# A change to a kernel

A Trainium2 kernel in raw Bass. Each change is traced through the code before it is run; then its result is given, and at the end why.

## The inputs

From the reference program:

~~~python
D_MODEL = 1024
BATCH = 1
SEQ = 512
DEPTH = 1
D_MIX = D_MODEL
M_HEADS = 4
M_DH = D_MODEL // 8
M_WIDTH = M_HEADS * M_DH
CONV_W = 4
CHUNK = 64
A_HEADS = 8
A_DH = D_MODEL // 16
A_WIDTH = A_HEADS * A_DH
IDX_HEADS = 8
IDX_DH = 64
TOPK_MAX = 256
Q_BLOCK = 128
P_HEADS = 8
N_KEYS = 128
N_EXPERTS = N_KEYS * N_KEYS
P_DK = 128
P_TOPK = 16
P_TOK_BLOCK = 128
EPS = 1e-6
_COL_SIZES = (M_WIDTH, M_WIDTH, M_WIDTH, M_WIDTH, M_HEADS, M_HEADS,
              A_WIDTH, A_DH, A_DH, IDX_HEADS * IDX_DH, IDX_DH, IDX_HEADS)
D_IN = 4 * M_WIDTH + 2 * M_HEADS + A_WIDTH + 2 * A_DH + IDX_HEADS * IDX_DH + IDX_DH + IDX_HEADS
F_GATE_OFFSET = 4 * M_WIDTH + M_HEADS
kernel_name = "hymba_mlstm_dsa_peer_block"
_drawn_inputs = setup_inputs
def setup_inputs(seed: int = 0) -> dict:
    key = jax.random.key(seed)
    ks = jax.random.split(key, 20)
    f32 = jnp.float32
    D = D_MODEL
    nrm = lambda k, s: jax.random.normal(k, s, f32)
    x = nrm(ks[0], (BATCH, SEQ, D))
    c = nrm(ks[1], (BATCH, D))
    w_ada = nrm(ks[2], (DEPTH, D, 6 * D)) * (0.5 * D ** -0.5)
    b_ada = nrm(ks[3], (DEPTH, 6 * D)) * 0.02
    norm1_g = 1.0 + 0.02 * nrm(ks[4], (DEPTH, D))
    w_in = nrm(ks[5], (DEPTH, D, D_IN)) * D ** -0.5
    f_bias = jnp.linspace(3.0, 6.0, M_HEADS, dtype=f32)
    b_in = (0.02 * nrm(ks[6], (DEPTH, D_IN))).at[:, F_GATE_OFFSET:F_GATE_OFFSET + M_HEADS].add(f_bias)
    conv_qk = nrm(ks[7], (DEPTH, CONV_W, 2 * M_WIDTH)) * CONV_W ** -0.5
    out_norm_m = 1.0 + 0.02 * nrm(ks[8], (DEPTH, M_WIDTH))
    out_norm_a = 1.0 + 0.02 * nrm(ks[9], (DEPTH, A_WIDTH))
    w_out = nrm(ks[10], (DEPTH, D_MIX, D)) * D_MIX ** -0.5
    norm2_g = 1.0 + 0.02 * nrm(ks[11], (DEPTH, D))
    w_peer_q = nrm(ks[12], (DEPTH, D, P_HEADS * P_DK)) * D ** -0.5
    peer_sub_keys = nrm(ks[13], (DEPTH, P_HEADS, 2, N_KEYS, P_DK // 2)) * (P_DK // 2) ** -0.5
    peer_u = nrm(ks[14], (DEPTH, N_EXPERTS, D)) * D ** -0.5
    peer_v = nrm(ks[15], (DEPTH, N_EXPERTS, D)) * P_HEADS ** -0.5
    final_g = 1.0 + 0.02 * nrm(ks[16], (D,))
    return {"x": x, "c": c, "w_ada": w_ada, "b_ada": b_ada, "norm1_g": norm1_g,
            "w_in": w_in, "b_in": b_in, "conv_qk": conv_qk, "out_norm_m": out_norm_m,
            "out_norm_a": out_norm_a, "w_out": w_out, "norm2_g": norm2_g,
            "w_peer_q": w_peer_q, "peer_sub_keys": peer_sub_keys, "peer_u": peer_u,
            "peer_v": peer_v, "final_g": final_g}
def setup_inputs(seed=0):
    import zlib
    import numpy as np
    out = dict(_drawn_inputs(seed))
    spreads = {}
    factors = {'norm1_g': 4.634,
     'out_norm_m': 79.053,
     'out_norm_a': 49.317,
     'norm2_g': 25.204,
     'final_g': 26.175}
    for name, (base, spread) in spreads.items():
        noise = np.random.default_rng([zlib.crc32(name.encode()), seed]).standard_normal(out[name].shape)
        drawn = base * np.exp(spread * noise) if base else spread * noise
        out[name] = __import__('jax').numpy.asarray(drawn.astype(out[name].dtype))
    for name, factor in factors.items():
        out[name] = (out[name] * factor).astype(out[name].dtype)
    return out
~~~

## The kernel

This version passes the check below. Parts that the changes do not touch are left out, as marked.

~~~python
import concourse.bass as bass
from concourse import mybir
from contextlib import ExitStack
D = 1024
T = 512
P = 128
KB = D // P
NT = T // P
CONV_W = 4
M_HEADS, M_DH = 4, 128
A_HEADS, A_DH = 8, 64
IDX_HEADS = 8
N_SEL = 128
P_HEADS, N_KEYS, P_TOPK = 8, 128, 16
EPS = 1e-6
Z_IQ, Z_IK, Z_MISC, Z_MQ, Z_MK, Z_AQ, Z_AK, Z_MV, Z_MO = 0, 4, 5, 6, 10, 14, 18, 19, 23
Z_TILES = 27
Z_HEAD = 6
ADA_HEAD, ADA_CHUNKS = 8, 24
MISC_MI, MISC_IW, MISC_MF, MISC_AV = 0, 8, 32, 64
C_C, C_BADA, C_N1, C_BIN, C_CONV = 0, 8, 56, 64, 91
C_OUTN, C_N2, C_FG, C_END = 123, 131, 139, 147
GROUPS = 4
GI = N_KEYS // GROUPS
UNIT = 512
RAW_SLOTS, SPLIT_SLOTS = 4, 2
ZU, OU, QU, EU = 2 * Z_TILES, 2 * KB, 2 * KB, 2 * GI
UNITS = ZU + OU + QU + 2 * GROUPS * EU
GT = 8
NEG, TAKEN = -1e30, -3e30
def stream_order():
    order = [("z", 0, ZU), ("o", 0, OU), ("q", 0, QU), ("u", 0, EU), ("u", 1, EU)]
    for g in range(GROUPS - 2):
        order += [("v", g, EU), ("u", g + 2, EU)]
    order += [("v", GROUPS - 2, EU), ("v", GROUPS - 1, EU)]
    first, at = {}, 0
    for name, g, n in order:
        first[name, g] = at
        at += n
    return order, first
class Steps:
    def __init__(self, eng, sem):
        self.eng, self.sem, self.n, self.turn, self.skipped = eng, sem, 0, None, 0
    def did(self, ins):
        ins.then_inc(self.sem, 1)
        self.n += 1
    def settle(self, back=0):
        n = self.n - back
        self.eng.wait_ge(self.sem, n if self.turn is None else self.turn + (n - self.skipped))
    def do(self, ins):
        self.did(ins)
        self.settle()
    def loop(self, start, end, per):
        return _StepLoop(self, start, end, per)
class Rounds(Steps):
    def turn_over(self):
        self.settle()
        self.eng.sem_clear(self.sem)
        self.n = 0
class _StepLoop:
    def __init__(self, steps, start, end, per):
        self.s, self.start, self.end, self.per = steps, start, end, per
    def __enter__(self):
        self.ctx = self.s.eng.Fori(self.start, self.end)
        i = self.ctx.__enter__()
        self.before = self.s.n
        self.s.turn, self.s.skipped = i * self.per, self.start * self.per
        return i
    def __exit__(self, *error):
        assert error[0] or self.s.n - self.before == self.per, (self.s.n - self.before, self.per)
        self.s.turn = None
        self.s.n = self.before + self.per * (self.end - self.start)
        return self.ctx.__exit__(*error)
def build_layer(nc, x_t, cols_in, wada_in, stream_in, keys_in, out):
    fp32, fp32r, u32, bf16 = mybir.dt.float32, mybir.dt.float32r, mybir.dt.uint32, mybir.dt.bfloat16
    ALU, ACT, AX = mybir.AluOpType, mybir.ActivationFunctionType, mybir.AxisListType
    ds = bass.ds
    ORDER, FIRST = stream_order()
    x2_dram = nc.dram_tensor("x2_dram", [P, KB, T], fp32, kind="Internal").ap()
    part_dram = nc.dram_tensor("part_dram", [GROUPS - 1, KB, P, T], fp32, kind="Internal").ap()
    BASE = 16512
    def at(name, shape, offset, dt=fp32):
        size = 2 if dt == bf16 else 4
        for n in shape[1:]:
            size *= n
        assert BASE + offset + size <= 229344, (name, offset, size)
        return nc.alloc_sbuf_tensor_at(name, shape, dt, offset=BASE + offset)
# ... lines 88 to 109 left out
    iota = at("iota", [P, N_KEYS], C0 + 864)
    ones = at("ones", [P, P], C0 + 1376)
    ident = at("ident", [P, P], C0 + 1888)
    silu_c = at("silu_c", [P, KB], C0 + 2400)
    key_rep = at("key_rep", [P, N_KEYS, GT], C0 + 2432, bf16)
    def fa(name, shape, offset, dt=fp32):
        return at(name, shape, 4 * offset, dt)
    def fb(name, shape, offset, dt=fp32):
        return at(name, shape, B0 + 4 * offset, dt)
    x = fa("x", [P, KB, T], 0)
    z = fa("z", [P, Z_TILES, T], 4096)
    ada_w0 = fa("ada_w0", [P, ADA_HEAD, KB, 256], 16384)
    ada_w = fa("ada_w", [P, 3, KB, 256], 17920)
    qk = fa("qk", [P, 2 * M_HEADS, T], 24064)
    mask = fa("mask", [P, 1280], 28160)
    score = fa("score", [P, 1152], 29440)
    misc_t = fa("misc_t", [P, NT, P], 30592)
    relu = fa("relu", [P, 2, T], 31104)
    emm = fa("emm", [P, NT, M_HEADS], 32128)
    wcol = fa("wcol", [P, NT, M_HEADS], 32144)
    den = fa("den", [P, NT, M_HEADS], 32160)
    hrs = fa("hrs", [P, NT, M_HEADS], 32176)
    best8 = fb("best8", [P, 3 * 8], 6144)
    s_max = fa("s_max", [P, 2], 32200)
    s_sum = fa("s_sum", [P, 2], 32208)
    s_neg = fa("s_neg", [P, 2], 32216)
    o_rs = fa("o_rs", [P, A_HEADS], 32224)
    v_aug = fa("v_aug", [P, NT, M_HEADS, M_DH + 1], 17920)
    num = fa("num", [P, NT, M_HEADS, M_DH + 1], 17920 + 2064)
    decay = fa("decay", [P, 1280], 17920 + 4128)
    hm = fa("hm", [P, NT, M_HEADS, M_DH], 4096 + T * Z_MQ)
    hm2 = fa("hm2", [P, NT, M_HEADS, M_DH], 4096 + T * Z_MK)
    h_tmp = fa("h_tmp", [P, KB, T], 4096)
    rstd = fa("rstd", [P, T], 4096 + T * KB)
    sq = fa("sq", [P, KB, T], 4096 + T * (KB + 1))
    prob = fb("prob", [P, 2, T], 0)
    prob_t = fb("prob_t", [P, 2, NT, P], 1024)
    att = fb("att", [P, A_HEADS, A_DH], 2048)
    att2 = fb("att2", [P, A_HEADS, A_DH], 2560)
    rows = fb("rows", [P, 5, T], 3072)
    R_LF, R_B, R_W, R_MX, R_M = range(5)
    sel = fb("sel", [P, M_HEADS, P], 5632)
    q_t = fa("q_t", [P, P_HEADS, T], 4096)
    s12 = fa("s12", [P, NT * P_HEADS, 2, N_KEYS], 16384)
# ... lines 154 to 168 left out
    bank = [nc.alloc_psum_tensor(f"bank{i}", [P, 512], fp32) for i in range(8)]
    ctx = ExitStack()
    with ctx:
        names = {}
        def S(name):
            if name not in names:
                names[name] = ctx.enter_context(nc.semaphore(name))
            return names[name]
        raw_ready = [S(f"raw_ready{i}") for i in range(RAW_SLOTS)]
        block = ctx.enter_context(nc.Block())
        tile_bank = bank[0:2]
        gate_bank = bank[2:4]
        sum_bank = bank[4:8]
        V_TR = Z_MV + 3
        TILE0 = {("z", 0): 0, ("o", 0): Z_TILES, ("q", 0): Z_TILES + KB}
        for g in range(GROUPS):
            TILE0["u", g] = Z_TILES + 2 * KB + g * GI
        @block.sync
        def _(sp):
            sp.wait_ge(S("x_in"), 16)
            for c in range(ADA_HEAD):
                sp.dma_start(ada_w0[:, c, :, :], wada_in[c]).then_inc(S(f"ada_head{c}"), 16)
            for n in range(RAW_SLOTS):
                sp.dma_start(raw[:, n, :], stream_in[n]).then_inc(raw_ready[n], 16)
            def refill(n, slot):
                sp.wait_ge(S("w_split"), n - (RAW_SLOTS - 1))
                src = stream_in[n] if isinstance(n, int) else stream_in[ds(n, 1), :, :].rearrange("a p f -> (a p) f")
                sp.dma_start(raw[:, slot, :], src).then_inc(raw_ready[slot], 16)
            def refills(first, end):
                turns = (end - first) // RAW_SLOTS
                if turns:
                    with sp.Fori(0, turns) as i:
                        for s in range(RAW_SLOTS):
                            refill(i * RAW_SLOTS + (first + s), (first + s) % RAW_SLOTS)
                for n in range(first + turns * RAW_SLOTS, end):
                    refill(n, n % RAW_SLOTS)
# ... lines 205 to 225 left out
            refills(at + 4 * KB, UNITS)
        def coef_lows(eng, own, subtract, g, other=None, halfway=(), beside=None):
            first, buf = FIRST["v", g], (g % 2) * GI
            def clow(k, s, i1):
                eng.wait_ge(S(f"c_high{g}"), k + 1)
                src = coef[:, i1, :] if isinstance(i1, int) else coef[:, ds(i1, 1), :]
                subtract(c_lo[:, s % SPLIT_SLOTS, :], src, c_hi[:, s % SPLIT_SLOTS, :].bitcast(fp32), ALU.subtract
                         ).then_inc(S(f"c_split{g}"), 1)
# ... lines 234 to 257 left out
        def _(pool):
# ... lines 259 to 271 left out
            def norm_low(n):
                for k in range(KB):
                    pool.wait_ge(S("h_high"), KB * n + k + 1)
                    pool.tensor_tensor(hs_lo[:, k, :], h_tmp[:, k, :], hs_hi[:, k, :].bitcast(fp32), ALU.subtract
                                       ).then_inc(S("h_low"), 1)
            def low(n, slot):
                pool.wait_ge(S("w_high"), n + 1)
                pool.tensor_tensor(w_lo[:, slot % SPLIT_SLOTS, :], raw[:, slot % RAW_SLOTS, :],
                                   w_hi[:, slot % SPLIT_SLOTS, :].bitcast(fp32), ALU.subtract).then_inc(S("w_split"), 1)
            def lows(first, count):
                with pool.Fori(0, count // 4) as i:
                    for u in range(4):
                        low(i * 4 + (first + u), first + u)
                for n in range(first + count // 4 * 4, first + count):
                    low(n, n)
# ... lines 287 to 308 left out
            for g in range(GROUPS):
# ... lines 310 to 312 left out
                elif g < GROUPS - 1:
                    lows(first + 2, EU)
                else:
                    lows(first + 2, EU - 4)
                    low(UNITS - 2, UNITS - 2)
# ... lines 318 to 321 left out
        def _(act):
            own = Steps(act, S("act_own"))
            A = act.activation
            act.dma_start(cols[:, :], cols_in).then_inc(S("cols_in"), 16)
            act.dma_start(x[:, :, :], x_t).then_inc(S("x_in"), 16)
            def ada_load(c):
                act.wait_ge(S("ada_used"), max(c - 2, ADA_HEAD))
                act.dma_start(ada_w[:, c % 3, :, :], wada_in[c]).then_inc(S(f"ada_in{c % 3}"), 16)
            act.wait_ge(S("cols_in"), 16)
            A(silu_c[:, :], cols[:, C_C:C_C + KB], ACT.Silu).then_inc(S("c_silu"), 1)
            act.wait_ge(S("x_in"), 16)
            for k in range(KB):
                A(sq[:, k, :], x[:, k, :], ACT.Square).then_inc(S("x_sq"), 1)
            act.sem_inc(S("tile_out"), 2)
            def high_at(i, slot, free=True):
                if free:
                    act.wait_ge(S("unit_done"), i * 4 + (slot - 1) if i is not None else slot - 1)
                full = 16 * (slot // RAW_SLOTS + 1)
                act.wait_ge(raw_ready[slot % RAW_SLOTS], i * 16 + full if i is not None else full)
                A(w_hi[:, slot % SPLIT_SLOTS, :], raw[:, slot % RAW_SLOTS, :], ACT.Copy).then_inc(S("w_high"), 1)
            def norm_high(n):
                act.wait_ge(S("mean_ready"), n + 1)
                A(rstd[:, :], rstd[:, :], ACT.Sqrt).then_inc(S("root_ready"), 1)
                for k in range(KB):
                    act.wait_ge(S("h_ready"), KB * n + k + 1)
                    A(hs_hi[:, k, :], h_tmp[:, k, :], ACT.Copy).then_inc(S("h_high"), 1)
            norm_high(0)
            high_at(None, 0, False)
            high_at(None, 1, False)
            def z_out(t, bankno):
                act.wait_ge(S("unit_done"), t * 2 + 2)
                dst = z[:, t, :] if isinstance(t, int) else z[:, ds(t, 1), :]
                b = cols[:, C_BIN + t:C_BIN + t + 1] if isinstance(t, int) else cols[:, ds(t + C_BIN, 1)]
                A(dst, tile_bank[bankno][:, :], ACT.Identity, bias=b).then_inc(S("tile_out"), 1)
            act.wait_ge(S("h_low"), KB)
            for c in range(ADA_HEAD, ADA_HEAD + 3):
                ada_load(c)
            with act.Fori(0, Z_HEAD // 2) as i:
                for j in range(2):
                    high_at(i, 2 * j + 2)
                    high_at(i, 2 * j + 3)
                    z_out(i * 2 + j, j)
            idx_tiles = [t for t in range(1, NT) for h in range(IDX_HEADS)]
            for t in range(Z_HEAD, Z_TILES):
                high_at(None, 2 * t + 2)
                high_at(None, 2 * t + 3)
                z_out(t, t % 2)
                if t == Z_HEAD:
                    act.wait_ge(S("misc_tr"), 1)
                    A(misc_t[:, :, :], bank[3][:, :].rearrange("p (t c) -> p t c", t=NT), ACT.Copy
                      ).then_inc(S("misc_ready"), 1)
                for n in range(4 * (t - Z_HEAD - 1), 4 * (t - Z_HEAD)):
                    if 0 <= n < len(idx_tiles):
                        w = (idx_tiles[n] + 1) * P
                        act.wait_ge(S("idx_dot"), n + 1)
                        if n >= 2:
                            act.wait_ge(S("idx_added"), n - 1)
                        A(relu[:, n % 2, 0:w], bank[4 + n % 4][:, 0:w], ACT.Relu).then_inc(S("idx_relu"), 1)
                if Z_HEAD < t <= Z_HEAD + ADA_CHUNKS - ADA_HEAD - 3:
                    ada_load(ADA_HEAD + 2 + t - Z_HEAD)
                if t == Z_MQ + 7:
                    f_row = z[32:36, Z_MISC, :]
                    own.do(A(rows[32:36, 0, :], f_row, ACT.Abs))
                    own.do(A(rows[32:36, 1, :], rows[32:36, 0, :], ACT.Exp, scale=-1.0))
                    A(rows[32:36, 2, :], rows[32:36, 1, :], ACT.Ln, bias=1.0).then_inc(S("soft_f"), 1)
                h = t - V_TR
                if 0 <= h < M_HEADS:
                    act.wait_ge(S("ada_used"), ADA_CHUNKS)
                    act.wait_ge(S("v_tr"), h + 1)
                    A(v_aug[:, :, h, 0:M_DH], bank[4 + h][:, :].rearrange("p (j d) -> p j d", j=NT),
                      ACT.Copy).then_inc(S("v_ready"), 1)
            act.wait_ge(S("tile_out"), Z_TILES + 2)
            for t in range(2 * M_HEADS):
                act.wait_ge(S("conv"), t + 1)
# ... lines 396 to 404 left out
            for h in range(M_HEADS):
                act.wait_ge(S("decay_arg"), h + 1)
                A(decay[:, :], decay[:, :], ACT.Exp).then_inc(S("decay_exp"), 1)
            act.wait_ge(S("hm_mean"), 1)
            A(hrs[:, :, :], hrs[:, :, :], ACT.Sqrt).then_inc(S("hm_root"), 1)
# ... lines 410 to 430 left out
            def highs(first, count):
                with act.Fori(0, count // 4) as i:
                    for u in range(4):
                        high_at(i, first + u)
# ... lines 435 to 440 left out
            def q_tiles():
                with act.Fori(0, KB // 2) as i:
                    for j in range(2):
                        u = ZU + OU + 2 + 2 * j
                        high_at(i, u)
                        high_at(i, u + 1)
                        t = i * 2 + j
                        act.wait_ge(S("unit_done"), t * 2 + (FIRST["q", 0] + 2))
                        A(q_t[:, ds(t, 1), :], tile_bank[(TILE0["q", 0] + j) % 2][:, :], ACT.Copy
                          ).then_inc(S("tile_out"), 1)
            act.wait_ge(S("h_low"), 2 * KB)
            q_tiles()
            for k in range(NT * P_HEADS // 2):
# ... lines 454 to 457 left out
            def u_tiles(g, base=0, count=GI // 2):
                with act.Fori(0, count) as i:
                    for j in range(2):
                        u = FIRST["u", g] + 2 + 2 * j
                        high_at(i, u)
                        high_at(i, u + 1)
                        act.wait_ge(S("unit_done"), i * 4 + (u + 0))
                        A(coef[:, ds(i * 2 + ((g % 2) * GI + j), 1), :], tile_bank[(TILE0["u", g] + j) % 2][:, :],
                          ACT.Gelu).then_inc(S("tile_out"), 1)
            def soft_gates():
                for t in range(NT):
                    act.wait_ge(S("top_shift"), t + 1)
                    A(top[:, t * 8:(t + 1) * 8, :], top[:, t * 8:(t + 1) * 8, :], ACT.Exp).then_inc(S("top_exp"), 1)
                for k in range(3):
                    act.wait_ge(S("slot_tr"), k + 1)
                    dst = (slot_i1, slot_i2, slot_gf)[k]
                    A(dst[:, :], bank[4 + k][:, :], ACT.Copy).then_inc(S("slot_out"), 1)
# ... lines 475 to 477 left out
                def chigh(slot, i1):
                    src = coef[:, i1, :] if isinstance(i1, int) else coef[:, ds(i1, 1), :]
                    A(c_hi[:, slot % SPLIT_SLOTS, :], src, ACT.Copy).then_inc(S(f"c_high{g}"), 1)
# ... lines 481 to 517 left out
        def _(dve):
            own = Steps(dve, S("dve_own"))
            rnd = Rounds(dve, S("dve_round"))
            V = nc.vector
            dve.sem_inc(S("gated"), 2)
            def mean(n, src_bank, rstd=rstd):
                dve.wait_ge(S("sq_sum"), n + 1)
                V.tensor_scalar(rstd[:, :], src_bank[:, :], 1.0 / D, EPS, ALU.mult, ALU.add
                                ).then_inc(S("mean_ready"), 1)
                dve.wait_ge(S("root_ready"), n + 1)
                own.do(V.reciprocal(rstd[:, :], rstd[:, :]))
            def scaled(n):
                for k in range(KB):
                    own.did(V.tensor_tensor(h_tmp[:, k, :], x[:, k, :], rstd[:, :], ALU.mult))
                own.settle()
            def normed(amp, shift):
                for k in range(KB):
                    V.tensor_scalar(h_tmp[:, k, :], h_tmp[:, k, :], amp[:, k:k + 1], ada[:, shift + k:shift + k + 1],
                                    ALU.mult, ALU.add).then_inc(S("h_ready"), 1)
            mean(0, bank[3])
            dve.wait_ge(S("x_in"), 16)
            scaled(0)
            dve.wait_ge(S("cols_in"), 16)
            dve.wait_ge(S("ada_used"), ADA_HEAD)
            own.do(V.tensor_tensor(ada[:, 0:16], bank[2][:, 0:16], cols[:, C_BADA:C_BADA + 16], ALU.add))
            own.do(V.scalar_tensor_tensor(out=amp1[:, :], in0=ada[:, 8:16], scalar=1.0, in1=cols[:, C_N1:C_N1 + 8],
                                          op0=ALU.add, op1=ALU.mult))
            normed(amp1, 0)
            dve.wait_ge(S("consts"), 1)
            dve.wait_ge(S("mask0"), 1)
            def conv_tile(c):
                dve.wait_ge(S("tile_out"), Z_MQ + c + 3)
                src, dst = z[:, Z_MQ + c, :], qk[:, c, :]
                tap = lambda j: cols[:, C_CONV + 4 * c + j:C_CONV + 4 * c + j + 1]
                own.do(V.tensor_scalar(dst, src, tap(CONV_W - 1), None, ALU.mult))
                for back in range(1, CONV_W):
                    ins = V.scalar_tensor_tensor(out=dst[:, back:T], in0=src[:, 0:T - back],
                                                 scalar=tap(CONV_W - 1 - back), in1=dst[:, back:T],
                                                 op0=ALU.mult, op1=ALU.add)
                    if back < CONV_W - 1:
                        own.do(ins)
                ins.then_inc(S("conv"), 1)
            def weights(t, h):
                return misc_t[:, t, MISC_IW + h:MISC_IW + h + 1]
            n, at_score = 0, 0
            for t in range(1, NT):
                w = (t + 1) * P
                dst = score[:, at_score:at_score + w]
                for h in range(IDX_HEADS):
                    dve.wait_ge(S("idx_relu"), n + 1)
                    if h == 0:
                        dve.wait_ge(S("misc_ready"), 1)
                        ins = V.tensor_scalar(dst, relu[:, n % 2, 0:w], weights(t, h), None, ALU.mult)
                    else:
                        dve.wait_ge(S("idx_added"), n)
                        ins = V.scalar_tensor_tensor(out=dst, in0=relu[:, n % 2, 0:w], scalar=weights(t, h), in1=dst,
                                                     op0=ALU.mult, op1=ALU.add)
                    ins.then_inc(S("idx_added"), 1)
                    n += 1
                    if n % 4 == 0:
                        conv_tile(n // 4 - 1)
                dve.wait_ge(S("idx_added"), n)
                own.do(V.tensor_scalar(dst, dst, 64.0 ** -0.5 * IDX_HEADS ** -0.5, None, ALU.mult))
                own.did(V.tensor_tensor(dst[:, t * P:w], dst[:, t * P:w], mask[:, 0:P], ALU.add))
                at_score += w
            own.settle()
            spans, at_score = [], 0
            for t in range(1, NT):
                spans.append(slice(at_score, at_score + (t + 1) * P))
                at_score += (t + 1) * P
            with dve.Fori(0, N_SEL // 8):
                for k, span in enumerate(spans):
                    rnd.did(V.max(best8[:, 8 * k:8 * k + 8], score[:, span]))
                for k, span in enumerate(spans):
                    rnd.settle(len(spans) - 1)
                    rnd.did(V.match_replace(score[:, span], best8[:, 8 * k:8 * k + 8], score[:, span], TAKEN))
                rnd.turn_over()
            V.tensor_scalar(mask[:, P:P + at_score], score[:, 0:at_score], (NEG + TAKEN) / 2, NEG, ALU.is_gt, ALU.mult
                            ).then_inc(S("mask_ready"), 1)
            for c in range(len(spans) * IDX_HEADS // 4, 2 * M_HEADS):
                conv_tile(c)
            dve.wait_ge(S("soft_f"), 1)
            R = lambda k: rows[0:4, k, :]
            own.do(V.scalar_tensor_tensor(out=R(R_LF), in0=z[32:36, Z_MISC, :], scalar=0.0, in1=rows[32:36, 2, :],
                                          op0=ALU.min, op1=ALU.subtract))
            own.do(V.memset(R(R_W), 1.0))
            own.do(V.tensor_tensor_scan(out=R(R_B), data0=R(R_W), data1=R(R_LF), initial=0.0, op0=ALU.mult, op1=ALU.add))
            own.do(V.tensor_tensor(R(R_W), z[0:4, Z_MISC, :], R(R_B), ALU.subtract))
            own.do(V.tensor_tensor_scan(out=R(R_MX), data0=R(R_W), data1=R(R_W), initial=0.0, op0=ALU.max, op1=ALU.max))
            V.tensor_tensor(R(R_M), R(R_B), R(R_MX), ALU.add).then_inc(S("rows_ready"), 1)
            dve.wait_ge(S("ada_used"), 24)
            V.tensor_tensor(ada[:, 16:48], bank[2][:, 16:48], cols[:, C_BADA + 16:C_BADA + 48], ALU.add
                            ).then_inc(S("ada_ready"), 1)
            dve.wait_ge(S("ada_ready"), 1)
            own.do(V.scalar_tensor_tensor(out=amp2[:, :], in0=ada[:, 32:40], scalar=1.0, in1=cols[:, C_N2:C_N2 + 8],
                                          op0=ALU.add, op1=ALU.mult))
            dve.wait_ge(S("ada_used"), 24)
            V.memset(v_aug[:, :, :, M_DH:M_DH + 1], 1.0).then_inc(S("v_ones"), 1)
            n = 0
            for h in range(M_HEADS):
                dve.wait_ge(S("neg_m"), h + 1)
                if h == 0:
                    dve.wait_ge(S("wcol_ready"), 1)
                else:
                    dve.wait_ge(S("num_half"), 2 * h)
                off = 0
                for j in range(NT):
                    w = (NT - j) * P
                    ins = V.tensor_scalar(decay[:, off:off + w], bank[2][:, j * P:T], wcol[:, j, h:h + 1], 0.0,
                                          ALU.add, ALU.min)
                    off += w
                ins.then_inc(S("decay_arg"), 1)
# ... lines 630 to 653 left out
            own.do(V.reduce_sum(hrs[:, :, :], hm2[:, :, :, :], AX.X))
            V.tensor_scalar(hrs[:, :, :], hrs[:, :, :], 1.0 / M_DH, EPS, ALU.mult, ALU.add).then_inc(S("hm_mean"), 1)
            dve.wait_ge(S("hm_root"), 1)
            own.do(V.reciprocal(hrs[:, :, :], hrs[:, :, :]))
            V.tensor_tensor(hm[:, :, :, :], hm[:, :, :, :], bc(hrs[:, :, :], M_DH), ALU.mult).then_inc(S("hm_ready"), 1)
            dve.wait_ge(S("mo_gate"), M_HEADS)
            for h in range(M_HEADS):
# ... lines 661 to 666 left out
            for t in range(NT):
# ... lines 668 to 678 left out
                    def finish(m, head):
                        dve.wait_ge(S("o_dot"), m + 1)
                        own.do(V.reciprocal(s_sum[:, m % 2:m % 2 + 1], s_sum[:, m % 2:m % 2 + 1]))
                        V.tensor_scalar(att[:, head, :], bank[2 + m % 2][:, 0:A_DH], s_sum[:, m % 2:m % 2 + 1], None,
                                        ALU.mult).then_inc(S("o_out"), 1)
# ... lines 684 to 689 left out
                own.do(V.reduce_sum(o_rs[:, :], att2[:, :, :], AX.X))
                V.tensor_scalar(o_rs[:, :], o_rs[:, :], 1.0 / A_DH, EPS, ALU.mult, ALU.add).then_inc(S("att_mean"), 1)
                dve.wait_ge(S("att_root"), t + 1)
                own.do(V.reciprocal(o_rs[:, :], o_rs[:, :]))
                V.tensor_tensor(att[:, :, :], att[:, :, :], o_rs[:, :].unsqueeze(2).broadcast_to([P, A_HEADS, A_DH]),
                                ALU.mult).then_inc(S("att_ready"), 1)
                dve.wait_ge(S("att_tr"), t + 1)
                V.tensor_tensor(z[:, Z_IQ:Z_IQ + 4, t * P:(t + 1) * P],
                                bank[2][:, :].rearrange("p (f q) -> p f q", f=4),
                                cols[:, C_OUTN + 4:C_OUTN + 8].unsqueeze(2).broadcast_to([P, 4, P]), ALU.mult
                                ).then_inc(S("cat_a"), 1)
                at_mask += w
            for k in range(KB):
                dve.wait_ge(S("unit_done"), FIRST["o", 0] + 2 * k + 2)
                V.scalar_tensor_tensor(out=x[:, k, :], in0=tile_bank[(TILE0["o", 0] + k) % 2][:, :],
                                       scalar=ada[:, 16 + k:17 + k], in1=x[:, k, :], op0=ALU.mult, op1=ALU.add
                                       ).then_inc(S("tile_out"), 1)
            dve.wait_ge(S("tile_out"), TILE0["o", 0] + KB + 2)
            mean(1, bank[3])
            scaled(1)
            normed(amp2, 24)
            dve.wait_ge(S("s_ready"), NT * P_HEADS // 2)
            H = P_HEADS
            for t in range(NT):
                sl = slice(t * H, (t + 1) * H)
                for h in range(H):
                    b = lambda a, k: best[:, t * H + h, a, 8 * k:8 * k + 8]
                    bi = lambda a, k: best_iu[:, t * H + h, a, 8 * k:8 * k + 8]
                    for k in range(2):
                        for a in range(2):
                            own.did(V.max(b(a, k), s12[:, t * H + h, a, :]))
                        for a in range(2):
                            own.settle(1)
                            own.did(V.max_index(bi(a, k), b(a, k), s12[:, t * H + h, a, :]))
                        if k == 0:
                            for a in range(2):
                                own.settle(1)
                                own.did(V.match_replace(s12[:, t * H + h, a, :], b(a, 0), s12[:, t * H + h, a, :], TAKEN))
                            own.settle()
# ... lines 729 to 774 left out
            def one_hots(g, i, par):
                if g or not isinstance(i, int):
                    dve.wait_ge(S("rows_used"), i + (g * (T // GT) - 1))
                keys_of = lambda table, n: table[:, ds(i * GT, GT)].unsqueeze(1).broadcast_to([P, n, GT])
                own.did(V.tensor_tensor(eq1[:, par, :, :], key_rep[:, g * GI:(g + 1) * GI, :], keys_of(slot_i1, GI),
                                        ALU.is_equal))
                V.tensor_tensor(rows2[:, par, :, :], key_rep[:, :, :], keys_of(slot_i2, N_KEYS), ALU.is_equal
                                ).then_inc(S("rows2_ready"), 1)
                own.settle()
                V.tensor_tensor(rows1[:, par, :, :, :], eq1[:, par, :, :].unsqueeze(1).broadcast_to([P, 3, GI, GT]),
                                slot_g[:, :, ds(i * GT, GT)].unsqueeze(2).broadcast_to([P, 3, GI, GT]), ALU.mult
                                ).then_inc(S("rows1_ready"), 1)
            def apply_gates(g, i, par):
                buf = (g % 2) * GI
                dve.wait_ge(S("rows_used"), i + (g * (T // GT) + 1))
                c = coef[:, buf:buf + GI, ds(i * GT, GT)]
                V.tensor_tensor(c, c, gate_bank[par][:, 0:GT * GI].rearrange("p (n e) -> p e n", n=GT), ALU.mult
                                ).then_inc(S("gated"), 1)
# ... lines 793 to 810 left out
            def sums_out(g, half, ds_=range(4)):
                dve.wait_ge(S("unit_done"), FIRST["v", g] + (half + 1) * GI)
                for d in ds_:
                    k = half * 4 + d
                    if g < GROUPS - 1:
                        if half:
                            dve.wait_ge(S(f"part_saved{d}"), 16 * (2 * g + 1))
                        V.tensor_copy(y_stage[g][:, d, :], sum_bank[d][:, :]).then_inc(S("y_out"), 1)
                    else:
                        V.scalar_tensor_tensor(out=part[:, 3, k, :], in0=sum_bank[d][:, :],
                                               scalar=ada[:, 40 + k:41 + k], in1=part[:, 3, k, :],
                                               op0=ALU.mult, op1=ALU.add).then_inc(S("sums_added"), 1)
            def v_phase(g):
                coef_lows(dve, own, V.tensor_tensor, g, None, (lambda: sums_out(g, 0, range(1)),
                                                          lambda: sums_out(g, 0, range(1, 4))))
                sums_out(g, 1)
# ... lines 827 to 845 left out
            def first_half_out():
                dve.wait_ge(S("x2_back"), 16 * KB)
                sums_out(GROUPS - 1, 0, range(1))
            def rest_out():
                sums_out(GROUPS - 1, 0, range(1, 4))
                dve.wait_ge(S("part_back"), 16 * KB * (GROUPS - 1))
                dve.wait_ge(S("sums_added"), 4)
            coef_lows(dve, own, V.tensor_tensor, GROUPS - 1, None, (first_half_out, rest_out), add_earlier)
            own.settle()
            sums_out(GROUPS - 1, 1)
            dve.wait_ge(S("sums_added"), KB)
            mean(2, bank[3], rstd_end)
            for k in range(KB):
                V.scalar_tensor_tensor(out=part[:, 2, k, :], in0=part[:, 3, k, :], scalar=cols[:, C_FG + k:C_FG + k + 1],
                                       in1=rstd_end[:, :], op0=ALU.mult, op1=ALU.mult).then_inc(S("out_ready"), 1)
        @block.tensor
        def _(pe):
            mm = nc.tensor.matmul
            def square_sums(n, sq=sq):
                for k in range(KB):
                    pe.wait_ge(S("x_sq"), KB * n + k + 1)
                    ins = mm(bank[3][:, :], ones[:, :], sq[:, k, :], start=(k == 0), stop=(k == KB - 1))
                ins.then_inc(S("sq_sum"), 1)
            def ada_chunk(c):
                if c < ADA_HEAD:
                    pe.wait_ge(S(f"ada_head{c}"), 16)
                    w = ada_w0[:, c, :, :]
                else:
                    done = c // 3 - (ADA_HEAD + (c - ADA_HEAD) % 3) // 3 + 1
                    pe.wait_ge(S(f"ada_in{c % 3}"), 16 * done)
                    w = ada_w[:, c % 3, :, :]
                for j in range(2):
                    for k in range(KB):
                        ins = mm(bank[2][:, 2 * c + j:2 * c + j + 1], w[:, k, j * P:(j + 1) * P],
                                 silu_c[:, k:k + 1], start=(k == 0), stop=(k == KB - 1))
                ins.then_inc(S("ada_used"), 1)
            def split_unit(u, out_of, start, stop, inputs=None):
                s = u % SPLIT_SLOTS
                half = 4 * (not start)
                for k in range(4):
                    if inputs:
                        pe.wait_ge(S(inputs[0]), inputs[1] + half + k + 1)
                    wh = w_hi[:, s, k * P:(k + 1) * P]
                    mm(out_of, wh, hs_hi[:, half + k, :], start=(start and k == 0), stop=False)
                    mm(out_of, wh, hs_lo[:, half + k, :], start=False, stop=False)
                    ins = mm(out_of, w_lo[:, s, k * P:(k + 1) * P], hs_hi[:, half + k, :], start=False,
                             stop=(stop and k == 3))
                return ins
            def tile(phase, i, j, extra=None, inputs=None):
                u0, t0 = FIRST[phase] + 2 * j, TILE0[phase] + j
                dst = tile_bank[t0 % 2][:, :]
                pe.wait_ge(S("tile_out"), i * 2 + (t0 + 1))
                for h in range(2):
                    pe.wait_ge(S("w_split"), i * 4 + (u0 + h + 1))
                    split_unit(u0 + h, dst, h == 0, h == 1, inputs).then_inc(S("unit_done"), 1)
                    if extra:
                        extra(i, 2 * j + h)
            def tiles(phase, count, extra=None, inputs=None):
                if inputs:
                    for j in range(2):
                        tile(phase, 0, j, extra, inputs if j == 0 else None)
                with pe.Fori(1 if inputs else 0, count // 2) as i:
                    for j in range(2):
                        tile(phase, i, j, extra)
            def transposes(dst, sources):
                for n, src in enumerate(sources):
                    w = src.shape[0]
                    ins = nc.tensor.transpose(dst[:, n * w:(n + 1) * w], src, ident[0:w, 0:w])
                return ins
            pe.wait_ge(S("consts"), 1)
            square_sums(0)
            pe.wait_ge(S("c_silu"), 1)
            for c in range(ADA_HEAD):
                ada_chunk(c)
            idx = [(t, h) for t in range(1, NT) for h in range(IDX_HEADS)]
            def index_product(n):
                t, h = idx[n]
                if n >= 4:
                    pe.wait_ge(S("idx_relu"), n - 3)
                r = slice(64 * (h % 2), 64 * (h % 2) + 64)
                mm(bank[4 + n % 4][:, 0:(t + 1) * P], z[r, Z_IQ + h // 2, t * P:(t + 1) * P],
                   z[r, Z_IK, 0:(t + 1) * P], start=True, stop=True).then_inc(S("idx_dot"), 1)
            def beside(i, unit):
                u = unit - 2 * Z_HEAD
                if u == 1:
                    pe.wait_ge(S("tile_out"), Z_HEAD + 2)
                    transposes(bank[3], [z[:, Z_MISC, t * P:(t + 1) * P] for t in range(NT)]).then_inc(S("misc_tr"), 1)
                for n in (2 * u - 4, 2 * u - 3):
                    if 0 <= n < len(idx):
                        index_product(n)
                if u >= 3 and u % 2 and u < 3 + 2 * (ADA_CHUNKS - ADA_HEAD):
                    ada_chunk(ADA_HEAD + (u - 3) // 2)
                h = unit // 2 - V_TR
                if unit % 2 and 0 <= h < M_HEADS:
                    pe.wait_ge(S("idx_relu"), len(idx))
                    pe.wait_ge(S("tile_out"), Z_MV + h + 3)
                    transposes(bank[4 + h], [z[:, Z_MV + h, t * P:(t + 1) * P] for t in range(NT)]
                               ).then_inc(S("v_tr"), 1)
            tiles(("z", 0), Z_HEAD, inputs=("h_low", 0))
            for t in range(Z_HEAD, Z_TILES):
                tile(("z", 0), 0, t, beside)
            pe.wait_ge(S("v_ready"), M_HEADS)
            pe.wait_ge(S("rows_ready"), 1)
            pe.wait_ge(S("misc_ready"), 1)
            for k, row in enumerate((R_W, R_M)):
                for j in range(NT):
                    c = 16 * k + 4 * j
# ... lines 953 to 959 left out
            for h in range(M_HEADS):
                if h:
                    pe.wait_ge(S("decay_arg"), h)
                mm(bank[2][:, :], sel[0:4, h, :], rows[0:4, R_MX, :], start=True, stop=True).then_inc(S("neg_m"), 1)
                for j in range(NT):
                    if n >= 2:
                        pe.wait_ge(S("decayed"), n - 1)
                    mm(bank[4 + n % 2][:, 0:(NT - j) * P], qk[:, M_HEADS + h, j * P:(j + 1) * P], qk[:, h, j * P:T],
                       start=True, stop=True).then_inc(S("qk_dot"), 1)
                    n += 1
                pe.wait_ge(S("decayed"), n)
# ... lines 971 to 988 left out
            def scores(n):
                t, h = divmod(n, A_HEADS)
                if n >= 2:
                    pe.wait_ge(S("s_masked"), n - 1)
                r = slice(64 * (h % 2), 64 * (h % 2) + 64)
                mm(bank[4 + n % 2][:, 0:(t + 1) * P], z[r, Z_AQ + h // 2, t * P:(t + 1) * P],
                   z[r, Z_AK, 0:(t + 1) * P], start=True, stop=True).then_inc(S("s_dot"), 1)
            heads = NT * A_HEADS
            pe.wait_ge(S("emm_ready"), 1)
# ... lines 998 to 1033 left out
            def gates(g, q, par):
                pe.wait_ge(S("gated"), q + (g * (T // GT) + 1))
                pe.wait_ge(S("rows1_ready"), q + (g * (T // GT) + 1))
                pe.wait_ge(S("rows2_ready"), q + (g * (T // GT) + 1))
                for n in range(GT):
                    dst = gate_bank[par][:, n * GI:(n + 1) * GI]
                    for k in range(3):
                        ins = mm(dst, rows2[:, par, :, n], rows1[:, par, k, :, n], start=(k == 0), stop=(k == 2))
                ins.then_inc(S("rows_used"), 1)
            def v_units(g, with_gates):
                first = FIRST["v", g]
                for half in range(2):
                    f = first + half * GI
                    def unit(i, u, start, stop):
                        s = (f + u) % SPLIT_SLOTS
                        pe.wait_ge(S("w_split"), i * 4 + (f + u + 1))
# ... lines 1050 to 1083 left out
_INS = ["x_t", "cols", "wada", "stream", "keys"]
def lay_out(inputs):
    import numpy as np
    a = {k: np.asarray(v) for k, v in inputs.items()}
# ... lines 1088 to 1117 left out
    def units(w):
        n = w.shape[1] // P
        return w.reshape(2, 4, P, n, P).transpose(3, 0, 2, 1, 4).reshape(2 * n, P, UNIT)
# ... lines 1121 to 1137 left out
def kernel(**inputs):
# ... lines 1139 to 1144 left out
    for name in _INS:
        arr = np.ascontiguousarray(laid[name])
        arrays[f"in_{name}"] = arr
        args.append(nc.dram_tensor(f"in_{name}", arr.shape, mybir.dt.float32, kind="ExternalInput").ap())
    out = nc.dram_tensor("out_t", [P, KB, T], mybir.dt.float32, kind="ExternalOutput").ap()
# ... lines 1150 to 1153 left out
~~~

## The check

Each version is built for the chip and then run in the instruction-level simulator with its race detector on. The run must end, and the outputs must be finite and agree with the reference within bounds. A version can fail by a data race, a semaphore race, a deadlock, NaN or inf, wrong values, a read of memory that it has not written, or a refusal by the build. The simulator fills memory that was never written with NaN and refuses most reads of bytes that still belong to an earlier tile.

## Change 1, to the kernel above

~~~diff
--- before.py
+++ after.py
@@ -123,20 +123,21 @@
     qk = fa("qk", [P, 2 * M_HEADS, T], 24064)
     mask = fa("mask", [P, 1280], 28160)
     score = fa("score", [P, 1152], 29440)
-    misc_t = fa("misc_t", [P, NT, P], 30592)
-    relu = fa("relu", [P, 2, T], 31104)
+    relu = fa("relu", [P, 2, T], 30592)
+    misc_t = fa("misc_t", [P, NT, P], 31616)
     emm = fa("emm", [P, NT, M_HEADS], 32128)
     wcol = fa("wcol", [P, NT, M_HEADS], 32144)
     den = fa("den", [P, NT, M_HEADS], 32160)
     hrs = fa("hrs", [P, NT, M_HEADS], 32176)
+    ada_acc = fb("ada_acc", [P, 2, 256], 6200)
     best8 = fb("best8", [P, 3 * 8], 6144)
     s_max = fa("s_max", [P, 2], 32200)
     s_sum = fa("s_sum", [P, 2], 32208)
     s_neg = fa("s_neg", [P, 2], 32216)
     o_rs = fa("o_rs", [P, A_HEADS], 32224)
-    v_aug = fa("v_aug", [P, NT, M_HEADS, M_DH + 1], 17920)
-    num = fa("num", [P, NT, M_HEADS, M_DH + 1], 17920 + 2064)
-    decay = fa("decay", [P, 1280], 17920 + 4128)
+    v_aug = fa("v_aug", [P, NT, M_HEADS, M_DH + 1], 4096 + T * Z_IQ)
+    decay = fa("decay", [P, 1280], 29440)
+    num = fb("num", [P, NT, M_HEADS, M_DH + 1], 0)
     hm = fa("hm", [P, NT, M_HEADS, M_DH], 4096 + T * Z_MQ)
     hm2 = fa("hm2", [P, NT, M_HEADS, M_DH], 4096 + T * Z_MK)
     h_tmp = fa("h_tmp", [P, KB, T], 4096)
@@ -179,6 +180,7 @@
         tile_bank = bank[0:2]
         gate_bank = bank[2:4]
         sum_bank = bank[4:8]
+        ADA_BESIDE = list(range(1, 7)) + list(range(8, 14)) + list(range(Z_TILES - 4, Z_TILES))
         V_TR = Z_MV + 3
         TILE0 = {("z", 0): 0, ("o", 0): Z_TILES, ("q", 0): Z_TILES + KB}
         for g in range(GROUPS):
@@ -325,7 +327,7 @@
             act.dma_start(cols[:, :], cols_in).then_inc(S("cols_in"), 16)
             act.dma_start(x[:, :, :], x_t).then_inc(S("x_in"), 16)
             def ada_load(c):
-                act.wait_ge(S("ada_used"), max(c - 2, ADA_HEAD))
+                act.wait_ge(S("ada_summed"), max(c - 2, ADA_HEAD))
                 act.dma_start(ada_w[:, c % 3, :, :], wada_in[c]).then_inc(S(f"ada_in{c % 3}"), 16)
             act.wait_ge(S("cols_in"), 16)
             A(silu_c[:, :], cols[:, C_C:C_C + KB], ACT.Silu).then_inc(S("c_silu"), 1)
@@ -356,13 +358,8 @@
             act.wait_ge(S("h_low"), KB)
             for c in range(ADA_HEAD, ADA_HEAD + 3):
                 ada_load(c)
-            with act.Fori(0, Z_HEAD // 2) as i:
-                for j in range(2):
-                    high_at(i, 2 * j + 2)
-                    high_at(i, 2 * j + 3)
-                    z_out(i * 2 + j, j)
             idx_tiles = [t for t in range(1, NT) for h in range(IDX_HEADS)]
-            for t in range(Z_HEAD, Z_TILES):
+            for t in range(Z_TILES):
                 high_at(None, 2 * t + 2)
                 high_at(None, 2 * t + 3)
                 z_out(t, t % 2)
@@ -377,8 +374,8 @@
                         if n >= 2:
                             act.wait_ge(S("idx_added"), n - 1)
                         A(relu[:, n % 2, 0:w], bank[4 + n % 4][:, 0:w], ACT.Relu).then_inc(S("idx_relu"), 1)
-                if Z_HEAD < t <= Z_HEAD + ADA_CHUNKS - ADA_HEAD - 3:
-                    ada_load(ADA_HEAD + 2 + t - Z_HEAD)
+                if t in ADA_BESIDE[:-3]:
+                    ada_load(ADA_HEAD + 3 + ADA_BESIDE.index(t))
                 if t == Z_MQ + 7:
                     f_row = z[32:36, Z_MISC, :]
                     own.do(A(rows[32:36, 0, :], f_row, ACT.Abs))
@@ -386,7 +383,6 @@
                     A(rows[32:36, 2, :], rows[32:36, 1, :], ACT.Ln, bias=1.0).then_inc(S("soft_f"), 1)
                 h = t - V_TR
                 if 0 <= h < M_HEADS:
-                    act.wait_ge(S("ada_used"), ADA_CHUNKS)
                     act.wait_ge(S("v_tr"), h + 1)
                     A(v_aug[:, :, h, 0:M_DH], bank[4 + h][:, :].rearrange("p (j d) -> p j d", j=NT),
                       ACT.Copy).then_inc(S("v_ready"), 1)
@@ -526,7 +522,7 @@
                                 ).then_inc(S("mean_ready"), 1)
                 dve.wait_ge(S("root_ready"), n + 1)
                 own.do(V.reciprocal(rstd[:, :], rstd[:, :]))
-            def scaled(n):
+            def scaled():
                 for k in range(KB):
                     own.did(V.tensor_tensor(h_tmp[:, k, :], x[:, k, :], rstd[:, :], ALU.mult))
                 own.settle()
@@ -534,9 +530,39 @@
                 for k in range(KB):
                     V.tensor_scalar(h_tmp[:, k, :], h_tmp[:, k, :], amp[:, k:k + 1], ada[:, shift + k:shift + k + 1],
                                     ALU.mult, ALU.add).then_inc(S("h_ready"), 1)
-            mean(0, bank[3])
-            dve.wait_ge(S("x_in"), 16)
-            scaled(0)
+            def ada_sums(chunks):
+                srcs = []
+                for c in chunks:
+                    if c < ADA_HEAD:
+                        dve.wait_ge(S(f"ada_head{c}"), 16)
+                        srcs.append(ada_w0[:, c, :, :])
+                    else:
+                        loads = c // 3 - (ADA_HEAD + (c - ADA_HEAD) % 3) // 3 + 1
+                        dve.wait_ge(S(f"ada_in{c % 3}"), 16 * loads)
+                        srcs.append(ada_w[:, c % 3, :, :])
+                    if c >= 2:
+                        dve.wait_ge(S("ada_used"), c - 1)
+                for k in range(KB):
+                    for c, w in zip(chunks, srcs):
+                        acc = ada_acc[:, c % 2, :]
+                        if k == 0:
+                            ins = V.tensor_scalar(acc, w[:, k, :], silu_c[:, k:k + 1], None, ALU.mult)
+                        else:
+                            own.settle(len(chunks) - 1)
+                            ins = V.scalar_tensor_tensor(out=acc, in0=w[:, k, :], scalar=silu_c[:, k:k + 1], in1=acc,
+                                                         op0=ALU.mult, op1=ALU.add)
+                        if k < KB - 1:
+                            own.did(ins)
+                        else:
+                            ins.then_inc(S("ada_summed"), 1)
+            dve.wait_ge(S("c_silu"), 1)
+            dve.wait_ge(S("cols_in"), 16)
+            for c in range(0, ADA_HEAD, 2):
+                ada_sums((c, c + 1))
+                if c == 2:
+                    mean(0, bank[3])
+                    dve.wait_ge(S("x_in"), 16)
+                    scaled()
             dve.wait_ge(S("cols_in"), 16)
             dve.wait_ge(S("ada_used"), ADA_HEAD)
             own.do(V.tensor_tensor(ada[:, 0:16], bank[2][:, 0:16], cols[:, C_BADA:C_BADA + 16], ALU.add))
@@ -545,6 +571,8 @@
             normed(amp1, 0)
             dve.wait_ge(S("consts"), 1)
             dve.wait_ge(S("mask0"), 1)
+            for c in range(ADA_HEAD, ADA_HEAD + 6):
+                ada_sums((c,))
             def conv_tile(c):
                 dve.wait_ge(S("tile_out"), Z_MQ + c + 3)
                 src, dst = z[:, Z_MQ + c, :], qk[:, c, :]
@@ -576,6 +604,7 @@
                     n += 1
                     if n % 4 == 0:
                         conv_tile(n // 4 - 1)
+                        ada_sums((ADA_HEAD + 5 + n // 4,))
                 dve.wait_ge(S("idx_added"), n)
                 own.do(V.tensor_scalar(dst, dst, 64.0 ** -0.5 * IDX_HEADS ** -0.5, None, ALU.mult))
                 own.did(V.tensor_tensor(dst[:, t * P:w], dst[:, t * P:w], mask[:, 0:P], ALU.add))
@@ -596,6 +625,8 @@
                             ).then_inc(S("mask_ready"), 1)
             for c in range(len(spans) * IDX_HEADS // 4, 2 * M_HEADS):
                 conv_tile(c)
+            for c in range(ADA_CHUNKS - 4, ADA_CHUNKS):
+                ada_sums((c,))
             dve.wait_ge(S("soft_f"), 1)
             R = lambda k: rows[0:4, k, :]
             own.do(V.scalar_tensor_tensor(out=R(R_LF), in0=z[32:36, Z_MISC, :], scalar=0.0, in1=rows[32:36, 2, :],
@@ -605,13 +636,13 @@
             own.do(V.tensor_tensor(R(R_W), z[0:4, Z_MISC, :], R(R_B), ALU.subtract))
             own.do(V.tensor_tensor_scan(out=R(R_MX), data0=R(R_W), data1=R(R_W), initial=0.0, op0=ALU.max, op1=ALU.max))
             V.tensor_tensor(R(R_M), R(R_B), R(R_MX), ALU.add).then_inc(S("rows_ready"), 1)
-            dve.wait_ge(S("ada_used"), 24)
+            dve.wait_ge(S("ada_used"), ADA_CHUNKS)
             V.tensor_tensor(ada[:, 16:48], bank[2][:, 16:48], cols[:, C_BADA + 16:C_BADA + 48], ALU.add
                             ).then_inc(S("ada_ready"), 1)
             dve.wait_ge(S("ada_ready"), 1)
             own.do(V.scalar_tensor_tensor(out=amp2[:, :], in0=ada[:, 32:40], scalar=1.0, in1=cols[:, C_N2:C_N2 + 8],
                                           op0=ALU.add, op1=ALU.mult))
-            dve.wait_ge(S("ada_used"), 24)
+            dve.wait_ge(S("idx_dot"), len(spans) * IDX_HEADS)
             V.memset(v_aug[:, :, :, M_DH:M_DH + 1], 1.0).then_inc(S("v_ones"), 1)
             n = 0
             for h in range(M_HEADS):
@@ -706,7 +737,7 @@
                                        ).then_inc(S("tile_out"), 1)
             dve.wait_ge(S("tile_out"), TILE0["o", 0] + KB + 2)
             mean(1, bank[3])
-            scaled(1)
+            scaled()
             normed(amp2, 24)
             dve.wait_ge(S("s_ready"), NT * P_HEADS // 2)
             H = P_HEADS
@@ -867,17 +898,10 @@
                     ins = mm(bank[3][:, :], ones[:, :], sq[:, k, :], start=(k == 0), stop=(k == KB - 1))
                 ins.then_inc(S("sq_sum"), 1)
             def ada_chunk(c):
-                if c < ADA_HEAD:
-                    pe.wait_ge(S(f"ada_head{c}"), 16)
-                    w = ada_w0[:, c, :, :]
-                else:
-                    done = c // 3 - (ADA_HEAD + (c - ADA_HEAD) % 3) // 3 + 1
-                    pe.wait_ge(S(f"ada_in{c % 3}"), 16 * done)
-                    w = ada_w[:, c % 3, :, :]
+                pe.wait_ge(S("ada_summed"), c + 1)
                 for j in range(2):
-                    for k in range(KB):
-                        ins = mm(bank[2][:, 2 * c + j:2 * c + j + 1], w[:, k, j * P:(j + 1) * P],
-                                 silu_c[:, k:k + 1], start=(k == 0), stop=(k == KB - 1))
+                    ins = mm(bank[2][:, 2 * c + j:2 * c + j + 1], ada_acc[:, c % 2, j * P:(j + 1) * P], ones[:, 0:1],
+                             start=True, stop=True)
                 ins.then_inc(S("ada_used"), 1)
             def split_unit(u, out_of, start, stop, inputs=None):
                 s = u % SPLIT_SLOTS
@@ -913,9 +937,11 @@
                     ins = nc.tensor.transpose(dst[:, n * w:(n + 1) * w], src, ident[0:w, 0:w])
                 return ins
             pe.wait_ge(S("consts"), 1)
-            square_sums(0)
-            pe.wait_ge(S("c_silu"), 1)
-            for c in range(ADA_HEAD):
+            for c in range(4):
+                ada_chunk(c)
+                if c == 1:
+                    square_sums(0)
+            for c in range(4, ADA_HEAD):
                 ada_chunk(c)
             idx = [(t, h) for t in range(1, NT) for h in range(IDX_HEADS)]
             def index_product(n):
@@ -933,17 +959,16 @@
                 for n in (2 * u - 4, 2 * u - 3):
                     if 0 <= n < len(idx):
                         index_product(n)
-                if u >= 3 and u % 2 and u < 3 + 2 * (ADA_CHUNKS - ADA_HEAD):
-                    ada_chunk(ADA_HEAD + (u - 3) // 2)
+                if unit % 2 and unit // 2 in ADA_BESIDE:
+                    ada_chunk(ADA_HEAD + ADA_BESIDE.index(unit // 2))
                 h = unit // 2 - V_TR
                 if unit % 2 and 0 <= h < M_HEADS:
                     pe.wait_ge(S("idx_relu"), len(idx))
                     pe.wait_ge(S("tile_out"), Z_MV + h + 3)
                     transposes(bank[4 + h], [z[:, Z_MV + h, t * P:(t + 1) * P] for t in range(NT)]
                                ).then_inc(S("v_tr"), 1)
-            tiles(("z", 0), Z_HEAD, inputs=("h_low", 0))
-            for t in range(Z_HEAD, Z_TILES):
-                tile(("z", 0), 0, t, beside)
+            for t in range(Z_TILES):
+                tile(("z", 0), 0, t, beside, ("h_low", 0) if t == 0 else None)
             pe.wait_ge(S("v_ready"), M_HEADS)
             pe.wait_ge(S("rows_ready"), 1)
             pe.wait_ge(S("misc_ready"), 1)
~~~

### Trace

1. The hunks, in order.
- Buffers: `relu` to 30592..31616 words and `misc_t` to 31616..32128. New `ada_acc` is at B words 6200..6712. `v_aug` goes onto z from word 4096, `decay` to 29440..30720, `num` to B words 0..2064.
- `ADA_BESIDE`: tiles 1-6, 8-13, 23-26.
- ScalarE: `ada_load` waits `ada_summed`; the looped head of z is unrolled; the loads move to `ADA_BESIDE[:-3]`; a wait on `ada_used` before `v_aug` goes.
- VectorE: `ada_sums` builds each chunk's weighted sum in `ada_acc`; it runs in pairs for chunks 0-7, singly for 8-23. The `v_aug` memset waits `idx_dot`. `scaled` loses its argument.
- TensorE: `ada_chunk` is two matmuls against `ones[:, 0:1]`; the start is reordered; z is unrolled.

2. Does old data in the moved buffers get overwritten early? `v_aug` has 4*4*129 = 2064 words, so it covers z tiles 0-3 and 16 words of tile 4 (`Z_IK`), short of `Z_MISC`. Its readers are the 24 index products. ScalarE writes after `v_tr`, and TensorE reaches `v_tr` after `idx_relu` 24; the memset waits `idx_dot` 24. Those two waits close it. Later `cat_a` rewrites tiles 0-3 after `att_tr`, a TensorE step after the heads in the printed order.

3. `decay` covers `score` and 128 words of `relu` slot 0. ScalarE's last `relu` write is read by VectorE under `idx_added`, which VectorE waits for at its full count. `score` is last read by the `mask_ready` instruction, earlier on VectorE, followed by several settled steps before `neg_m`. Nothing here reads a value too soon.

4. `num` shares bytes with `prob`, `prob_t` and 16 words of `att`. Those belong to attention, which VectorE begins after `hm` is settled. The lines moving `num` are partly left out. `ada_acc` begins after `best8` (ends at 6168), and `rows` and `sel` end at 6144. The remaining B buffers and the distance to the next region are in left-out lines, so the total cannot be formed.

5. Can the chunk loads lock up? The first three, chunks 8-10, wait `ada_summed` 8. Chunk 11 at tile 1 waits 9, and slot 11 % 3 = 2 held chunk 8, so the right buffer is released. At tile 8, index 6 loads chunk 17 and waits 15, that is chunk 14. VectorE sums 14 after n = 4 and `conv_tile(0)`, which waits `tile_out` 6+0+3 = 9, tile 6's output. ScalarE has issued it, and relus 0-3 went out at tile 7. Chunk 14 also waits `ada_used` 13, chunk 12 at TensorE's tile 5.

6. A middle trip: at tile 9 chunk 18 waits 16, meaning chunk 15 after n = 8; relus 4-7 went at tile 8, and `ada_used` 14 is chunk 13 at tile 6. At tile 13 chunk 22 waits 20, chunk 19 after n = 24; relus 20-23 went at tile 12. The last trip, tile 23, loads chunk 23 and waits 21; chunk 20 follows the selection and needs `ada_used` 19 (chunk 18 at tile 12). TensorE takes chunk 23 at tile 26. No cycle.

7. The start: VectorE sums 0 and 1; TensorE does chunks 0, 1, then `square_sums(0)`. VectorE sums 2 and 3 after `ada_used` 1 and 2, then `mean(0)` waits `sq_sum` 1, already on its way. Chunks 4 and 5 wait 3 and 4, met by chunks 2 and 3. It drains.

8. PSUM bank 2: each column is one matmul with `start=True`, `stop=True`, so cleared bits in the bank lose no partial sum. VectorE's read of `bank[2][:, 0:16]` waits `ada_used` 8, and chunk 8's matmul waits `ada_summed` 9, which VectorE gives only after that read is settled by `own.do`. No collision. Both operands are fp32 in SBUF, and `ones` is covered by `consts`.

9. Reuse of `ada_acc[:, c % 2]`: the k = 0 write of chunk c waits `ada_used` c-1, which is chunk c-2's matmuls finished. Closed.

10. The chain over k in `ada_sums`: is each read of `acc` behind its write? For one chunk, `own.settle(0)` before k waits for k-1. For a pair (0, 1), let n = 0. At k = 0 chunk 0 makes n = 1 and chunk 1 makes n = 2. At k = 1 chunk 0 waits 1 (its own k = 0), n = 3; chunk 1 waits 2 (its own k = 0), n = 4. At k = 6, chunk 0 makes n = 13, chunk 1 makes n = 14.

11. At k = 7, chunk 0 waits 14-1 = 13, its own k = 6: right. Its instruction takes the other branch, `ins.then_inc(S("ada_summed"), 1)`, so n stays 14. Chunk 1 then runs `own.settle(1)` and waits 13 again. Its own k = 6 write of `ada_acc[:, 1, :]` is number 14. Nothing between is a wait: `dve.wait_ge` on loads and `ada_used` stands before the k loop.

12. Could VectorE's order cover it? The instruction order is c k6, c+1 k6, c k7, c+1 k7, and the last reads `in1=acc` written two before. The Trainium skill's VectorE page says the DRAIN does not make a same-engine read-after-write safe, and also that one intervening Vector op removed the stale read in its measurement. So values may well come out right, but no semaphore orders the pair. The kernel waits in such places elsewhere: `one_hots` runs `own.settle()` although the `rows2` instruction stands between the `eq1` write and its read. The same gap occurs for all four pairs, at chunks 1, 3, 5, 7.

13. The unrolled z tiles: `high_at(None, 2*t+2)` waits `unit_done` 2t+1 and raw count 16*(slot//4+1), the same as the looped form. `beside` for tiles under 6 has u below 0, so only `ada_chunk` runs. `tile(..., inputs)` at t = 0 matches the peeled form.

14. Weighing: the moved buffers, loads and PSUM use close in the printed lines. The unordered read of `ada_acc[:, 1, :]` at k = 7 is present on every schedule, and it occurs in the first pair, before any output. The forecast is a report of a data race on VectorE over `ada_acc`; the remaining doubt is whether the detector accepts the in-order engine with an instruction between.

Verdict before the run: it fails with a data race (chance of passing: 14 in 100).

### Result

The version failed with a data race.

~~~text
RaceCondition: Single-core race (core 0)
READ(ada_acc_87) without proper synchronization with prior op WRITE(ada_acc_87) which is DVE instruction #14, but this READ is only synchronized with DVE instructions through #13.
Prior Instruction I-2793 : DVE TensorScalarPtr wait:S[dve_own]>=12 out=[dt.float32@ada_acc_87_set+256:[[512, 128], [1, 256]]] in=[dt.float32@ada_w0_76_set+3584:[[16384, 128], [1, 256]], dt.float32@silu_c_72_set+6:[[8, 128], [1, 1]], dt.float32@ada_acc_87_set+256:[[512, 128], [1, 256]]] op0=AluOpType.mult reverse0=False op1=AluOpType.add reverse1=False apply_transpose=False is_tensor_scalar_addr=False is_scalar_tensor_tensor=True is_tensor_tensor_scan=False negate_second_output=False  update:S[dve_own]++1
Current Instruction I-2797 : DVE TensorScalarPtr wait:S[dve_own]>=13 out=[dt.float32@ada_acc_87_set+256:[[512, 128], [1, 256]]] in=[dt.float32@ada_w0_76_set+3840:[[16384, 128], [1, 256]], dt.float32@silu_c_72_set+7:[[8, 128], [1, 1]], dt.float32@ada_acc_87_set+256:[[512, 128], [1, 256]]] op0=AluOpType.mult reverse0=False op1=AluOpType.add reverse1=False apply_transpose=False is_tensor_scalar_addr=False is_scalar_tensor_tensor=True is_tensor_tensor_scan=False negate_second_output=False  update:S[ada_summed]++1
~~~

## Trying a fix

Step 11 found it: current I-2797 is chunk 1's k = 7 read of `ada_acc` at +256, waiting `dve_own` 13, while prior I-2793, its k = 6 write, is DVE instruction #14. Settling every counted step before the last k supplies 14 and serves all four pairs.

~~~diff
--- before.py
+++ after.py
@@ -549,5 +549,5 @@
                             ins = V.tensor_scalar(acc, w[:, k, :], silu_c[:, k:k + 1], None, ALU.mult)
                         else:
-                            own.settle(len(chunks) - 1)
+                            own.settle(len(chunks) - 1 if k < KB - 1 else 0)
                             ins = V.scalar_tensor_tensor(out=acc, in0=w[:, k, :], scalar=silu_c[:, k:k + 1], in1=acc,
                                                          op0=ALU.mult, op1=ALU.add)
~~~

At k = 7 both chunks of the first pair now wait 14, so each covers its own k = 6 write; later pairs follow the same count. Single chunks still settle to zero. The wait counts only increments already issued, so it adds no deadlock, and it adds no space. What remains is a hidden fault in the moved buffers, chiefly `num` and `ada_acc` beside B-region tenants in left-out lines. Chance of passing: 85 in 100.

The patched version passed the check.

The pass confirms that the one changed `settle` ends the reported race and leaves none in the other three pairs, and that nothing in the B region fails in this check; the patched version was not run on a chip. The patch cures the fault with slightly more order than needed: at k = 7 the pair's first chunk now waits for its partner's k = 6 write too. No part of the change is lost.

## Why change 1 failed

The rule behind the message: a VectorE read of SBUF must be ordered behind VectorE's own earlier write of those bytes, by a wait that proves the write complete (directly or through other engines) or by an explicit drain, even on the same engine. The subtraction in `settle` holds only while the partner's instruction has been counted. Before the change these sums had no such chain on VectorE: TensorE accumulated over k in `bank[2]`.

On a chip harm is unlikely: the Trainium skill's VectorE page reports that one intervening Vector op removed the stale read in its measurements, and chunk 0's k = 7 instruction stands between. Those were other instructions, and this kernel was not run on a chip.

The trace in hindsight. Steps 10 and 11 decided it. One phrase in step 11 is false: "Nothing between is a wait". Chunk 0's k = 7 settle and chunk 1's own settle both come after the k = 6 write, and neither count reaches that write. Step 12 rightly extends the gap to chunks 1, 3, 5 and 7; the failing run showed only the first. The doubt in step 14, whether the detector accepts an in-order engine with an instruction between, is settled: it does not. The patched version also takes the moved buffers, the chunk loads and the bank 2 accesses of steps 2 to 9 through the simulator. Step 4 left the B region partly open because its lines are left out; the pass showed no fault there.

To carry over. When interleaved chains share one step counter and `settle` subtracts a fixed number, recount the iteration whose instructions increment another semaphore. The partner's instruction no longer raises the count there, so for a chain that comes after such an instruction the same subtraction drops the chain's own last write.
